# Hybrid transformer layer: delta-rule and latent attention, then routed experts

A Trainium2 kernel in Tile, and a series of changes to it. Each change is traced through the code, then its result is given.

The kernel runs one layer over 256 tokens of width 1024, carving most of its SBUF buffers by hand out of one arena tile (`Arena`) and its PSUM use out of one eight-bank tile through `bank(i)`. Attention outputs and output weights are split into high and low parts by `split` on ScalarE, VectorE and GpSimd, and `mm3` multiplies the parts on TensorE for the output projection. The expert stage walks `UNITS`: `gate_up(u)` computes the hidden activations, `transp(u)` turns them so that features lie on partitions, `down(u - 1)` projects them back, and `scatter` adds each finished pair of items into the four banks of `py`. Waits between engines are generated from tracked reads and writes. Within the expert loop TensorE and the sync queue keep the order in which the code is written.

## The inputs

The reference program's inputs, by name, type and shape:

~~~text
x: float32 [1, 256, 1024]
c: float32 [1, 1024]
positions: int32 [1, 256]
ada_w: float32 [1, 1024, 6144]
ada_b: float32 [1, 6144]
norm1_g: float32 [1, 1024]
w_in: float32 [1, 1024, 2736]
q_norm_g: float32 [1, 384]
w_q_b: float32 [1, 384, 768]
kv_norm_g: float32 [1, 256]
w_kv_b: float32 [1, 256, 1024]
mla_out_g: float32 [1, 512]
conv_w: float32 [1, 4, 1536]
A_log: float32 [1, 8]
dt_bias: float32 [1, 8]
gdn_norm_g: float32 [1, 64]
w_out: float32 [1, 1024, 1024]
norm2_g: float32 [1, 1024]
router_w: float32 [1, 1024, 32]
router_b: float32 [1, 32]
w_gate_up: float32 [1, 32, 1024, 2048]
b_gate_up: float32 [1, 32, 2048]
w_down: float32 [1, 32, 1024, 1024]
b_down: float32 [1, 32, 1024]
final_g: float32 [1024]
~~~

## The kernel

This version passes the check below. Parts that the changes do not touch are left out, as marked.

~~~python
import numpy as np
from contextlib import ExitStack
import concourse.bass as bass
import concourse.tile as tile
from concourse import mybir
from concourse._compat import with_exitstack
F32 = mybir.dt.float32
F32R = mybir.dt.float32r
I32 = mybir.dt.int32
BF16 = mybir.dt.bfloat16
AF = mybir.ActivationFunctionType
OP = mybir.AluOpType
AX = mybir.AxisListType
PSUM = bass.MemoryType.PSUM
D = 1024
T = 256
EPS = 1e-6
NE = 32
CAP = 64
BIG = 3.0e38
_COLS = {}
_n = 0
# ... lines 23 to 29 left out
NCONST = _n
# ... lines 31 to 33 left out
    def put(name, a):
        lo, hi = _COLS[name]
        c[:, lo:hi] = a.reshape(128, hi - lo)
# ... lines 37 to 104 left out
class Arena:
    def __init__(self, t, places):
        self.t, self.places, self.holes = t, list(places), []
    def add(self, t, cols):
        self.holes.append((t, 0, cols))
    def alloc(self, n, low=False):
# ... lines 111 to 113 left out
        if not fit:
            raise MemoryError(f"{n} of {sorted(h[1:] for h in self.holes)}")
        t, lo, hi = min(fit, key=lambda h: h[2] - h[1] if not low else h[1])
        at = lo if low else hi - n
        self.holes.remove((t, lo, hi))
        for h in ((t, lo, at), (t, at + n, hi)):
            if h[2] > h[1]:
                self.holes.append(h)
        return Buf(t, at, n)
    def free(self, *bufs):
        for b in bufs if not self.places else ():
            t, lo, hi = b.t, b.at, b.at + b.n
            for h in list(self.holes):
                if h[0] is t and h[2] == lo:
                    lo = h[1]
                    self.holes.remove(h)
                elif h[0] is t and h[1] == hi:
                    hi = h[2]
                    self.holes.remove(h)
            self.holes.append((t, lo, hi))
    def take(self, b):
        t, lo, hi = next(h for h in self.holes if h[0] is b.t and h[1] <= b.at and b.at + b.n <= h[2])
        self.holes.remove((t, lo, hi))
        self.holes += [h for h in ((t, lo, b.at), (t, b.at + b.n, hi)) if h[2] > h[1]]
    def room(self, n):
        return sum((h[2] - h[1]) // n for h in self.holes)
class Buf:
    def __init__(self, t, at, n):
        self.t, self.at, self.n = t, at, n
        self.ap = t[:, at:at + n]
    def __getitem__(self, k):
        return self.ap[k]
    def r(self, *a, **k):
        return self.ap.rearrange(*a, **k)
class Rot:
    def __init__(self, mem, n, bufs):
        self.b = [mem.alloc(n) for _ in range(bufs)]
        self.mem, self.i = mem, 0
    def __call__(self):
        self.i += 1
        return self.b[self.i % len(self.b)].ap
    def free(self):
        self.mem.free(*self.b)
ARENA = 34816
PLACES = [3072, 7680, 20480, 15360, 9552, 25088, 6656, 21760, 10240, 0, 26112, 28160, 17056, 31744, 22528, 23040, 32768, 4608, 19456, 5120, 13824, 11264, 512, 25088, 7680, 2560, 16384, 18432, 29440, 20480, 2048, 27136, 7168, 4608, 3584, 14336, 8192, 22528, 26112, 27136, 11264, 3584, 6656, 19456, 5632, 2048, 25088, 26624, 32256, 28160, 512, 10240, 7680, 1024, 11264, 3072, 27136, 4608, 10240, 18432, 4608, 18432, 30720, 9216, 8192, 20480, 21504, 6656, 29696, 27136, 2048, 28160, 7680, 31744, 3072, 29184, 3584, 2048, 25088, 22784, 26368, 22528, 26112, 23040, 23552, 24576, 24064]
NSLOT = 6
NSMALL = 4062
STATIC = 2
LAND = [11, 13, 12, 19, 0, 6, 9, 10, 7, 14, 15, 18, 8, 17, 16, 5, 3, 1, 2, 4]
ITEMS = [(r, 0, CAP) for r in range(STATIC)]
_kinds = {"D": [(r, h, CAP >> h) for r in range(2, 6) for h in range(2)], "A": [(r, 0, CAP) for r in range(6, 18)],
          "B": [(r, 0, CAP // 2) for r in range(18, NE)]}
for _k in "BDBADBAADBAADBABB":
    ITEMS += [_kinds[_k].pop(0) for _ in range(2)]
assert not any(_kinds.values())
UNITS = []
for _n, (_r, _, _) in enumerate(ITEMS):
    if UNITS and ITEMS[UNITS[-1][0]][0] == _r:
        UNITS[-1].append(_n)
    else:
        UNITS.append([_n])
def plan_chunks():
    use = []
    for u in range(len(UNITS) + 1):
        if u < len(UNITS):
            use += [("gu", ITEMS[UNITS[u][0]][0], k) for k in range(8)]
        if u:
            use += [("dn", ITEMS[UNITS[u - 1][0]][0], k) for k in range(4)]
    return use
@with_exitstack
def tile_hybrid_layer(ctx: ExitStack, tc: tile.TileContext, A, out: bass.AP):
    nc = tc.nc
    cst = ctx.enter_context(tc.tile_pool(name="cst", bufs=1))
    slots = ctx.enter_context(tc.tile_pool(name="slots", bufs=1))
    ps = ctx.enter_context(tc.tile_pool(name="ps", bufs=1, space=PSUM)).tile([128, 4096], F32, name="ps")
    mem = Arena(cst.tile([128, ARENA], F32, name="arena"), PLACES)
    al, fr = mem.alloc, mem.free
    def bank(i, n=1):
        return ps[:, 512 * i:512 * (i + n)]
    with tc.high_priority(offset=-15):
        class Banks:
            def __init__(self, *ids):
                self.ids, self.i = ids, 0
            def __call__(self, name=None):
                self.i += 1
                return bank(self.ids[(self.i - 1) % len(self.ids)])
        smalls = cst.tile([128, NSMALL], F32, name="smalls")
        used = [0]
    def sm(name, n):
        at = used[0]
        used[0] += n
        assert used[0] <= NSMALL
        return smalls[:, at:at + n]
    def c3(name, *shape):
        ap = sm(name, int(np.prod(shape)))
        if len(shape) == 1:
            return ap
        if len(shape) == 2:
            return ap.rearrange("p (a b) -> p a b", a=shape[0])
        return ap.rearrange("p (a b c) -> p a b c", a=shape[0], b=shape[1])
    def bcast_row(ap, n):
        return bass.AP(tensor=ap.tensor, offset=ap.offset, ap=[[0, 128], [1, n]])
    def bc(ap, *shape):
        return ap.to_broadcast([ap.shape[0]] + list(shape))
    with tc.high_priority(offset=-247):
        V, S, PE, G = nc.vector, nc.scalar, nc.tensor, nc.gpsimd
# ... lines 220 to 222 left out
    def XA(*a, **k):
        if not table:
            return S.activation(*a, **k)
        with tc.issue_after(table[-1].ins):
            return S.activation(*a, **k)
    def rstd(dst, src, scale):
        XA(dst, src, AF.Ln, bias=eps_t, scale=scale)
        XA(dst, dst, AF.Exp, scale=-0.5)
    with tc.high_priority(offset=240):
        last_hi = [None]
    def f32(ap):
        return ap.bitcast(F32)
    def mm3(o, a, b, start, stop):
        PE.matmul(o, a[0], b[0], start=start, stop=False, skip_group_check=True)
        PE.matmul(o, a[0], b[1], start=False, stop=False, skip_group_check=True)
        PE.matmul(o, a[1], b[0], start=False, stop=stop, skip_group_check=True)
    def split(hi, lo, src, eng=None):
        last_hi[0] = S.activation(hi, src, AF.Copy)
        if eng:
            for c in range(0, 1024, 256):
                c = slice(c, c + 256)
                eng.tensor_tensor(lo[:, c], src[:, c], f32(hi)[:, c], op=OP.subtract)
        else:
            V.tensor_tensor(lo, src, f32(hi), op=OP.subtract)
    cT = sm("cT", 8)
    nc.sync.dma_start(cT, A["c"])
    posi = cst.tile([128, T], I32, name="posi")
    nc.scalar.dma_start(posi, bcast_row(A["positions"], T))
    K = cst.tile([128, NCONST], F32, name="K")
    nc.scalar.dma_start(K[:, 0:129], A["consts"][:, 0:129])
    early = sm("early", 1137)
    vec, vc, dg = early[:, 0:128], early[:, 128:241], early[:, 241:497]
    pmSs = [early[:, 497:625], early[:, 625:753]]
    rw = early[:, 753:1009].rearrange("p (k e) -> p k e", k=8)
    gg, egs = early[:, 1009:1073], early[:, 1073:1137].rearrange("p (a t h) -> p a t h", a=4, t=2)
    nc.scalar.dma_start(vec, A["vec"])
    xb = al(2048)
    xt = xb.r("p (t d) -> p t d", t=2)
    for t in range(2):
        nc.sync.dma_start(xt[:, t], A["x"][t * 128:(t + 1) * 128, :])
    GR = [(0, 1), (1, 1), (2, 2), (4, 2), (6, 2)]
    def load_head(g):
# ... lines 265 to 267 left out
        for a in range(2):
# ... lines 269 to 272 left out
            b.append(w)
        for lo, hi in ((0, 1024), (1024, 1712)):
            w = al((hi - lo) * n, low=True)
            nc.sync.dma_start(w.r("p (k n) -> p k n", k=n), A["w_in"][c, lo:hi].rearrange("(k p) n -> p k n", p=128))
            b.append(w)
        return b
# ... lines 279 to 283 left out
    def kc(name):
        lo, hi = _COLS[name]
        return K[:, lo:hi]
    with tc.high_priority(offset=-35):
        ident = kc("ident")
        lt, leb, bones, tri = kc("lt"), kc("leb"), kc("bones"), kc("tri")
        cmask, le64, iota = kc("cmask"), kc("le64"), kc("iota")
        ones = sm("ones", 128)
        V.memset(ones, 1.0)
        pz = Banks(0, 1, 2, 3)
        p = pz()
        PE.transpose(p[:, 0:128], vec, ident)
        V.tensor_copy(vc, p[:, 0:113])
        n1c, n2c, qgc, kgc = vc[:, 0:8], vc[:, 8:16], vc[:, 16:19], vc[:, 19:21]
        cwc = vc[:, 21:69].rearrange("p (i m) -> p i m", i=4)
        ogc, abc = vc[:, 69:73], vc[:, 73:113]
    def sigm(dst, src):
        XA(dst, src, AF.Exp, scale=-1.0)
        XA(dst, dst, AF.Ln, bias=1.0)
        XA(dst, dst, AF.Exp, scale=-1.0)
    with tc.high_priority(offset=60):
# ... lines 305 to 319 left out
    def rotary():
        V.tensor_copy(kk, posi)
        V.tensor_scalar(ang, kk, kc("freq"), None, op0=OP.mult)
        MAGIC = 12582912.0
        V.tensor_scalar(kk, ang, 0.15915494309189535, MAGIC, op0=OP.mult, op1=OP.add)
        V.tensor_scalar(kk, kk, MAGIC, None, op0=OP.subtract)
        rem = 2.0 * np.pi
        for bits in (2.0 ** -5, 2.0 ** -13, 2.0 ** -21, None):
# ... lines 328 to 337 left out
    for q in range(4):
        p = pz()
        for dd in range(2):
            for t in range(2):
                PE.transpose(p[:, dd * 256 + t * 128:dd * 256 + t * 128 + 128],
                             xt[:, t, (2 * q + dd) * 128:(2 * q + dd + 1) * 128], ident)
        o = xT[:, 2 * q:2 * q + 2].rearrange("p k t -> p (k t)")
        if q % 2:
# ... lines 346 to 354 left out
    FS = [slots.tile([128, 2048], F32R, name=f"fs{i}", tag=f"slot{i}") for i in range(NSLOT)]
# ... lines 356 to 358 left out
    def wslot():
        turn[0] += 1
        return FS[2 + turn[0] % (NSLOT - 2)]
# ... lines 362 to 427 left out
    def load_vz(s, b):
        for w, a in zip(b, range(2)):
            nc.sync.dma_start(w.rearrange("p (k n) -> p k n", k=4),
                              A["w_in"][a * 512:(a + 1) * 512, 1712 + s * 512:2224 + s * 512].rearrange("(k p) n -> p k n", p=128))
        return b
# ... lines 433 to 440 left out
    lat = latb.r("p (t n) -> p t n", t=2)
    def conv(ac, src, m):
        S.activation(ac, src, AF.Identity, scale=cwc[:, 3, m:m + 1])
        for s in (1, 2, 3):
            V.scalar_tensor_tensor(ac[:, s:256], src[:, 0:256 - s], cwc[:, 3 - s, m:m + 1], ac[:, s:256], op0=OP.mult, op1=OP.add)
    with tc.high_priority(offset=430):
        QNb = al(2048)
        QN = QNb.r("p (m s t) -> p m s t", m=4, s=2)
# ... lines 449 to 527 left out
    def pair():
        b = al(1024)
        return b, [b[:, 0:512], b[:, 512:1024]]
    def h8(ap):
        return ap.rearrange("p (h i) -> p h i", h=8)
    def over(ap):
        return ap[:, None, :].to_broadcast([128, 8, 64])
    def along(ap, n=8):
        return ap[:, :, None].to_broadcast([ap.shape[0], n, 64])
# ... lines 537 to 561 left out
            def m4(ap):
                return ap[:, cl].rearrange("p (m i) -> p m i", m=4)
# ... lines 564 to 570 left out
    VC = VCb.r("p (m t) -> p m t", m=4)
# ... lines 572 to 576 left out
    with tc.high_priority(offset=-17):
        fr(*vwb)
        zw = load_vz(1, [slots.tile([128, 2048], F32, name=f"zs{i}", tag=f"slot{i}") for i in (2, 3)])
    with tc.high_priority(offset=-10):
        gslot = [slots.tile([128, 2048], F32, name=f"gs{i}", tag=f"slot{i}") for i in range(NSLOT - 2, NSLOT)]
# ... lines 582 to 671 left out
    def diag(o, a, b, t):
        for h in range(8):
            for r in range(4):
                rs, cl = slice(32 * r, 32 * r + 32), slice(256 * t + 32 * h, 256 * t + 32 * h + 32)
                PE.matmul(o[rs, 32 * h:32 * h + 32], a[rs, cl], b[rs, cl], start=True, stop=True, tile_position=(32 * r, 32 * r))
    for t in range(2):
        cl = slice(256 * t, 256 * t + 256)
# ... lines 679 to 685 left out
    for t in range(2):
        cl = slice(256 * t, 256 * t + 256)
        p = Gh[t]()
        for h in range(8):
            for c in range(2):
                lo, up = slice(64 * c, 64 * c + 32), slice(64 * c + 32, 64 * c + 64)
                ch = slice(256 * t + 32 * h, 256 * t + 32 * h + 32)
                PE.matmul(p[up, 32 * h:32 * h + 32], MT[t][lo, h * 64 + 32:h * 64 + 64], TNb[lo, ch], start=True, stop=True,
                          tile_position=(64 * c, 64 * c + 32))
        for c in range(2):
            up = slice(64 * c + 32, 64 * c + 64)
            S.activation(PPb[up, cl], p[up, 0:256], AF.Copy)
        p = Gh[t]()
        for h in range(8):
            for c in range(2):
                lo, up = slice(64 * c, 64 * c + 32), slice(64 * c + 32, 64 * c + 64)
                ch = slice(256 * t + 32 * h, 256 * t + 32 * h + 32)
                PE.matmul(p[lo, 32 * h:32 * h + 32], PPb[up, ch], TTb[up, ch], start=True, stop=True,
                          tile_position=(64 * c + 32, 64 * c))
        hs = slice(8 * t, 8 * t + 8)
        for r in range(4):
# ... lines 707 to 721 left out
    with tc.issue_after(inv16.ins):
        for t in range(2):
            p = vb()
            for m in range(4):
                PE.transpose(p[:, m * 128:(m + 1) * 128], VC[:, m, t * 128:(t + 1) * 128], ident)
            for q in range(2):
                V.tensor_tensor(Vt[t].rearrange("p (q m d) -> p q m d", q=2, m=4)[:, q],
# ... lines 729 to 731 left out
            for m in range(4):
                PE.transpose(p[:, m * 128:(m + 1) * 128], QN[:, m, 0, t * 128:(t + 1) * 128], ident)
            for q in range(2):
                V.tensor_tensor(Kt[t].rearrange("p (q m d) -> p q m d", q=2, m=4)[:, q],
# ... lines 736 to 746 left out
    with tc.issue_after(inv16.ins):
        for t in range(2):
            sg = tv()
            sigm(sg, pz2[t])
            V.tensor_mul(z[:, t], pz2[t], sg)
            G.tensor_tensor(z[:, t].rearrange("p (h d) -> p h d", h=8), z[:, t].rearrange("p (h d) -> p h d", h=8),
                            gg[:, None, :].to_broadcast([128, 8, 64]), op=OP.mult)
    with tc.high_priority(offset=-183):
        rowb = al(1024)
        nc.sync.dma_start(rowb[0:1], A["gt2_b"])
        gemv(2)
        fr(rowb)
        V.scalar_tensor_tensor(G2c, G2c, 1.0, n2c, op0=OP.add, op1=OP.mult)
        rw2 = c3("rw2", 8, NE)
        V.tensor_tensor(rw2, rw, G2c[:, :, None].to_broadcast([128, 8, NE]), op=OP.mult)
        p = bank(3)
    for k in range(8):
        PE.matmul(p[:, 0:NE], bc(sh2c[:, k:k + 1], 128), rw[:, k], start=k == 0, stop=k == 7)
    V.tensor_tensor(rb, rb, p[:, 0:NE], op=OP.add)
    gt2 = K[:, 129:641]
    for j in range(4):
        r = slice(64 * (j // 2), 64 * (j // 2) + 64)
        PE.matmul(p[r, j % 2 * 256:j % 2 * 256 + 256], bc(ident[:, 32 * j:32 * j + 1], 64), accs[:, 256:512], start=True, stop=True,
                  tile_position=(0, r.start))
    S.activation(gt2, p, AF.Copy)
    with tc.high_priority(offset=-70):
        TE = MT
    with tc.high_priority(offset=250):
        for t in range(2):
            V.tensor_tensor(h8(TE[t]), h8(T64[t]), along(neg_eg[:, t]), op=OP.mult)
    with tc.high_priority(offset=-235):
        ob, og, kS = XXb, [X0b.ap, X1b.ap], off
        vn = [MDb.ap] * 2
        Ss = [TNb[:, 0:256], TNb[:, 256:512]]
        St = None
    for n in range(4):
        t, c = divmod(n, 2)
        r = slice(c * 64, c * 64 + 64)
        if n:
            pks = [bank(0), bank(1)]
            for s in range(2):
                for m in range(4):
# ... lines 789 to 830 left out
    with tc.high_priority(offset=35):
        with tc.issue_after(inv16.ins):
            qhb, khb, vtb = al(2048), al(2048), al(1024)
            qh, kh = qhb.r("p (h t) -> p h t", h=8), khb.r("p (h t) -> p h t", h=8)
            vt = vtb.r("p (t n) -> p t n", t=2)
            def rope(p):
                tm = tm2()
                raw, tm = tm[:, 0:256], tm[:, 256:512]
                S.activation(raw, p[:, 0:256], AF.Copy)
                PE.matmul(p[:, 256:512], kc("rot"), raw, start=True, stop=True)
                V.tensor_mul(raw, raw, cosT)
                V.tensor_mul(tm, p[:, 256:512], sinT)
                return raw, tm
            p = M2()
            for t in range(2):
                k4 = rtb[:, t * 128:(t + 1) * 128]
                G.tensor_copy(k4.rearrange("p (c a) -> p c a", c=4), lat[:, t, None, 640:672].to_broadcast([128, 4, 32]))
                PE.transpose(p[:, t * 128:(t + 1) * 128], k4, ident)
            ra, rb_ = rope(p)
            V.tensor_tensor(kh[64:96, 0:4], ra[64:96, None, :].to_broadcast([32, 4, 256]), rb_[64:96, None, :].to_broadcast([32, 4, 256]), op=OP.add)
            for i in range(4, 8):
                G.tensor_tensor(kh[64:96, i], ra[64:96], rb_[64:96], op=OP.add)
            for m in range(4):
                for w, o, k0, nk in ((wqb, qh, 0, 3), (wkv, kh, 3, 2)):
                    p = M2()
                    for k in range(nk):
                        PE.matmul(p[:, 0:256], w[:, k, 128 * m:128 * m + 128], lT[:, k0 + k], start=k == 0, stop=k == nk - 1)
                    S.activation(o[0:64, 2 * m], p[0:64, 0:256], AF.Copy)
                    V.tensor_copy(o[0:64, 2 * m + 1], p[64:128, 0:256])
            for m in range(2):
                p = M2()
                for k in range(3):
                    PE.matmul(p[:, 0:256], wqb[:, k, 512 + 128 * m:640 + 128 * m], lT[:, k], start=k == 0, stop=k == 2)
                ra, rb_ = rope(p)
                for j in range(4):
                    rs = slice(32 * j, 32 * j + 32)
                    (V if j % 2 else G).tensor_tensor(qh[64:96, 4 * m + j], ra[rs], rb_[rs], op=OP.add)
            for t in range(2):
                p = M2()
                for k in range(2):
                    PE.matmul(p, lT[:, 3 + k, t * 128:(t + 1) * 128], wkv[:, k, 512:1024], start=k == 0, stop=k == 1)
                S.activation(vt[:, t], p, AF.Copy)
    wob = {}
    fr(hTb)
    fr(latb, lTb, rtb, csb, wqb_b, wkv_b)
    for k in (4, 5, 6, 7, 0, 1, 2, 3):
        wob[k] = al(1024)
        nc.sync.dma_start(wob[k].ap, A["w_out"][k * 128:(k + 1) * 128])
    with tc.high_priority(offset=395):
        SC = 96.0 ** -0.5
# ... lines 881 to 886 left out
    with tc.high_priority(offset=120):
        for t in range(2):
            L = 128 * (t + 1)
            for m in range(4):
                pss = sb2()[:, 0:2 * L].rearrange("p (q n) -> p q n", q=2)
                for q in range(2):
                    PE.matmul(pss[:, q], qh[0:96, 2 * m + q, t * 128:(t + 1) * 128], kh[0:96, 2 * m + q, 0:L], start=True, stop=True)
                dg = pss[:, :, L - 128:L]
                V.tensor_tensor(dg, dg, cmask[:, None, :].to_broadcast([128, 2, 128]), op=OP.add)
                mx, su = st4[:, m, 4 * t:4 * t + 2], st4[:, m, 4 * t + 2:4 * t + 4]
                V.tensor_reduce(mx, pss, axis=AX.X, op=OP.max)
                V.tensor_scalar(mx, mx, -SC, None, op0=OP.mult)
                s = sr()[:, 0:2 * L].rearrange("p (q n) -> p q n", q=2)
                for q in range(2):
                    XA(s[:, q], pss[:, q], AF.Exp, bias=mx[:, q:q + 1], scale=SC, accum_out=su[:, q:q + 1])
                V.reciprocal(su, su)
                for q in range(2):
                    V.tensor_scalar(s[:, q], s[:, q], su[:, q:q + 1], None, op0=OP.mult)
                p = bank(6)
                for q in range(2):
                    for b in range(t + 1):
                        PE.transpose(p[:, q * L + b * 128:q * L + b * 128 + 128], s[:, q, b * 128:(b + 1) * 128], ident)
                pt = ptr()[:, 0:2 * L]
                S.activation(pt, p[:, 0:2 * L], AF.Copy)
                po = bank(7)[:, m * 128:(m + 1) * 128]
                for q in range(2):
                    h = 2 * m + q
                    for b in range(t + 1):
                        PE.matmul(po[q * 64:(q + 1) * 64], vt[:, b, h * 64:(h + 1) * 64], pt[:, q * L + b * 128:q * L + b * 128 + 128],
                                  start=b == 0, stop=b == t, tile_position=(0, 64 * q))
                V.tensor_copy(oT[:, m, t * 128:(t + 1) * 128], po)
    with tc.high_priority(offset=117):
        pms = bank(4)[:, 0:256]
    for m in range(4):
        sq = tm2()
        S.activation(sq[:, 0:256], oT[:, m], AF.Square)
        PE.matmul(pms, ones, sq[:, 0:256], start=m == 0, stop=m == 3)
    rm = tm2()[:, 0:256]
    rstd(rm, pms, 1.0 / 512)
    with tc.high_priority(offset=-247):
        for m in range(4):
            V.scalar_tensor_tensor(oT[:, m], oT[:, m], ogc[:, m:m + 1], rm, op0=OP.mult, op1=OP.mult)
            split(cH[:, m], cL[:, m], oT[:, m])
    so = c3("so", 2, 8)
    with tc.high_priority(offset=-183):
        for t in range(2):
# ... lines 933 to 943 left out
                            z[:, t].rearrange("p (m q d) -> p q m d", m=4, q=2), op=OP.mult)
            p = bank(t)
            for m in range(4):
                PE.transpose(p[:, m * 128:(m + 1) * 128], on2[:, m * 128:(m + 1) * 128], ident)
            pm4 = p.rearrange("p (m t) -> p m t", m=4)
            split(cH[:, 4:8, t * 128:(t + 1) * 128], cL[:, 4:8, t * 128:(t + 1) * 128], pm4)
    pmx = [bank(0), bank(1), bank(2), bank(3)]
    def mix(dc):
        return pmx[dc // 2][:, (dc % 2) * 256:(dc % 2) * 256 + 256]
    wsp = {}
    with tc.high_priority(offset=145):
        for i in range(2, 5):
            FS[i] = slots.tile([128, 2048], F32R, name=f"fw{i}", tag=f"slot{i}")
    def addend(k, dc, start, stop):
        c = slice(dc * 128, dc * 128 + 128)
        mm3(mix(dc), (wsp[k][0][:, c], wsp[k][1][:, c]), (cH[:, k], cL[:, k]), start, stop)
    for n, k in enumerate((4, 5, 6, 7, 0, 1, 2, 3)):
        w = FS[2 + n % 3]
        split(w[:, 0:1024], w[:, 1024:2048], wob[k].ap, G if n < 4 else None)
        wsp[k] = (w[:, 0:1024], w[:, 1024:2048])
        for dc in range(8 if n < 6 else 0):
            addend(k, dc, n == 0 and dc % 2 == 0, False)
    fr(*wob.values())
    x2T = xT
    pl, pq2 = bank(4), bank(5)
    def sq4(d):
        return t2.b[d % 4 // 2][:, d % 2 * 256:d % 2 * 256 + 256]
    for dc in range(8):
        addend(2, dc, False, False)
        addend(3, dc, False, True)
        V.scalar_tensor_tensor(x2T[:, dc], mix(dc), gt1c[:, dc:dc + 1], x2T[:, dc], op0=OP.mult, op1=OP.add)
        S.activation(sq4(dc), x2T[:, dc], AF.Square)
        for o, a, b in ((pl, lambda d: rw2[:, d], lambda d: x2T[:, d]), (pq2, lambda d: ones[:, 0:32], sq4)) if dc % 4 == 3 else ():
            for d in range(dc - 3, dc + 1):
                js = slice(32 * (d % 4), 32 * (d % 4) + 32)
                PE.matmul(o[js, 0:256], a(d), b(d), start=dc < 4, stop=dc > 3, tile_position=(0, js.start))
    with tc.high_priority(offset=180):
        plS, pqS = t2()[:, 0:256], t2()[:, 0:256]
# ... lines 982 to 1006 left out
    with tc.high_priority(offset=-25):
        trib, onesb = K[:, 963:1027].bitcast(BF16), early[:, 1024:1088].bitcast(BF16)
        Mb = early[:, 1088:1120].bitcast(BF16).rearrange("p (t e) -> p t e", t=2)
        G.tensor_copy(trib, tri)
        G.tensor_copy(onesb, ones)
        v8, nm, den = c3("v8", 2, 8), sm("nm", 2), sm("den", 2)
    for t in range(2):
# ... lines 1014 to 1018 left out
    def spin(n, after, o=bank(2)):
        for _ in range(n):
            with tc.issue_after(after.ins):
                after = PE.matmul(o, ident, bgu, start=True, stop=True)
    spin(2, routed)
    V.tensor_tensor(Mb, l2, lg, op=OP.not_equal)
# ... lines 1025 to 1035 left out
    for t in range(2):
        for q in range(2):
            p = px()
            for d in range(4):
                PE.transpose(p[:, d * 128:(d + 1) * 128], x2T[:, 4 * q + d, t * 128:(t + 1) * 128], ident)
            S.activation(xt[:, t, q * 512:(q + 1) * 512], p, AF.Copy)
    fr(xTb)
    chunks, chunk = plan_chunks(), {}
    regs = {}
    def expert(r):
        if r < STATIC:
            return slice(r, r + 1)
        if r not in regs:
            regs[r] = nc.sync.value_load(idx[0:1, r:r + 1], min_val=0, max_val=NE - 1)
        return bass.ds(regs[r], 1)
    def pump(static=False):
        free = []
        while len(free) < len(chunks) and mem.room(2048) > 0 and not (static and chunks[len(free)][1] >= STATIC):
            free.append(al(2048, low=True))
        for b in [free[i] for i in LAND] if static else free:
# ... lines 1056 to 1078 left out
    for i in range(NSLOT):
        mem.add(slots.tile([128, 2048], F32, name=f"ws{i}", tag=f"slot{i}"), 2048)
    pump(static=True)
    PW, XT = pwb.rearrange("p (t n) -> p t n", t=2), xgb.r("p (k n) -> p k n", k=8)
    ACT = {}
    oh = ohb.rearrange("p (t n) -> p t n", t=2)
    def hot(eng, o, r, half, w, twice, sc):
        for t in range(2):
            at = (posB if half else pos)[:, t, r:r + 1] if r >= STATIC else pw[:, t, 0, r:r + 1]
# ... lines 1088 to 1092 left out
    def cols_of(n):
        at = ITEMS[n - 1][2] if n % 2 else 0
        return slice(at, at + ITEMS[n][2])
    def places(b, eng):
        for i, (r, half, w) in enumerate(ITEMS[2 * b:2 * b + 2]):
            if eng is V:
                hot(V, oh[:, :, cols_of(2 * b + i)], r, half, w, False, r2t)
            else:
                hot(G, PW[:, :, i * CAP:(i + 1) * CAP], r, half, w, True, (wr if r >= STATIC else W)[:, :, r:r + 1])
    def fetch(k, o, n):
        for t in range(2):
            PE.matmul(o, xt[:, t, k * 128:(k + 1) * 128], oh[:, t, 0:n], start=t == 0, stop=t == 1)
    def fetched(k, o, n):
        S.activation(XT[:, k, 0:n], o, AF.Identity, bias=sh2c[:, k:k + 1], scale=G2c[:, k:k + 1])
    def gather(b):
        n = cols_of(2 * b + 1).stop
        p = [pb("pgx"), pb("pgx")]
        for f in (fetch, fetched):
            for k in range(8):
                f(k, p[k // 4][:, k % 4 * n:k % 4 * n + n], n)
# ... lines 1113 to 1120 left out
    def bufs_of(u, n):
        return mt2b if n > UNITS[u][0] else mt2
    def gate_up(u, before=lambda k: None, after=lambda k: None):
        e, parts = ITEMS[UNITS[u][0]][0], []
        for n in UNITS[u]:
            m = ITEMS[n][2]
            pgu, nj = [pb("pgate"), pb("pup")] if m == CAP else [pb("pgu")], 128 // m
            parts.append((n, m, pgu, [(pgu[j // nj][j % nj * m:j % nj * m + m, :], j % nj * m) for j in range(4)]))
        for n, m, _, o in parts:
            for j in range(4):
                r = slice(32 * j, 32 * j + 32)
                PE.matmul(o[j][0], bc(permr[r, e:e + 1] if e >= STATIC else ident[r, 32 * j + e:32 * j + e + 1], m), bgu[r],
                          start=True, stop=False, tile_position=(32 * j, o[j][1]))
        for k in range(8):
            before(k)
            w = chunk["gu", e, k]
            for n, m, _, o in parts:
                for j in range(4):
                    PE.matmul(o[j][0], XT[:, k, cols_of(n)], w[:, j * 512:(j + 1) * 512], start=False, stop=k == 7, tile_position=(0, o[j][1]))
            fr(w)
            after(k)
            pump()
        for n, m, pgu, _ in parts:
            ACT[n] = swiglu(pgu, bufs_of(u, n)) if m == CAP else swiglu([pgu[0][0:64], pgu[0][64:128]], bufs_of(u, n), rows=64)
    def transp(u):
        for n in UNITS[u]:
            p, m = pb("pat"), 2 * ITEMS[n][2]
            for k in range(4):
                PE.transpose(p[:, k * m:(k + 1) * m], ACT[n][:, k * 128:(k + 1) * 128], ident[0:m, 0:m])
            at = bufs_of(u, n)[3][:, 0:4 * m]
            S.activation(at, p[:, 0:4 * m], AF.Copy)
            ACT[n] = at
            if n % 2:
                if pending:
                    scatter(pending.pop())
                p = pb("ppw")
                for t in range(2):
                    PE.transpose(p[:, t * 128:(t + 1) * 128], PW[:, t], ident)
                S.activation(pwt, p[:, 0:256], AF.Copy)
    def down(u):
        e, parts = ITEMS[UNITS[u][0]][0], []
        for n in UNITS[u]:
            m = ITEMS[n][2]
            parts.append((n, m, CAP // m, pb("pdn"), ACT[n].rearrange("p (q h s) -> p q h s", q=4, h=2)))
        for k in range(4):
            w = chunk["dn", e, k]
            for n, m, na, p, at in parts:
                for f in (2 * k, 2 * k + 1):
                    h, q = divmod(f, 4)
                    for b in range(2):
                        c = b * 64 + f % na * m
                        PE.matmul(p[c:c + m, :], at[:, q, h], w.r("p (a n) -> p a n", a=2)[:, f % 2, b * 512:(b + 1) * 512],
                                  start=f < na, stop=f >= 8 - na, tile_position=(0, c))
            fr(w)
            pump()
        for n, _, _, p, _ in parts:
            for b in range(2):
                r = slice(b * 64, b * 64 + 64)
                V.tensor_mul(yr[b][n % 2 * 64:n % 2 * 64 + 64], p[r], gt2[r])
    pending, started = [], []
    def scatter(b):
        started.append(b)
        for t in range(2):
            for b in range(2):
                PE.matmul(py[t][b], pwt[:, t * 128:(t + 1) * 128], yr[b], start=len(started) == 1, stop=False, skip_group_check=True)
    def blocks():
        mr = c3("mr", 2, NE)
        V.tensor_scalar(mr, pos, 0.0, None, op0=OP.is_ge)
        yield
        po = pb("poff")
        for t in range(2):
            PE.matmul(po[0:NE, 0:1], mr[:, t], ones[:, 0:1], start=t == 0, stop=t == 1)
        nbt, nb = sm("nbt", 4), sm("nb", 1)
        V.tensor_tensor(nbt[0:NE], po[0:NE, 0:1].to_broadcast([NE, 4]), kc("thr")[0:NE], op=OP.is_gt)
        V.tensor_reduce(nb[0:NE], nbt[0:NE], axis=AX.X, op=OP.add)
        yield
        PE.matmul(po[:, 64:64 + NE], bc(nb[0:NE], 128), tri[0:NE, 0:NE], start=True, stop=True)
        PE.matmul(po[:, 128:128 + NE], bc(nb[0:NE], 128), leb[0:NE, 0:NE], start=True, stop=True)
        bfrom, bto = sm("bfrom", NE), sm("bto", NE)
        V.tensor_copy(bfrom, po[:, 64:64 + NE])
        V.tensor_copy(bto, po[:, 128:128 + NE])
        kb, ob, slot1 = c3("kb", 2, NE), c3("ob", 2, NE), c3("slot1", 2, NE)
        V.tensor_tensor(slot1, pos, kc("base")[:, None, :].to_broadcast([128, 2, NE]), op=OP.subtract)
        V.tensor_scalar(mr, slot1, 0.0, None, op0=OP.is_ge)
        V.tensor_scalar(kb, slot1, 64.0, None, op0=OP.is_ge)
        for k in (128.0, 192.0):
            V.scalar_tensor_tensor(kb, slot1, k, kb, op0=OP.is_ge, op1=OP.add)
        V.scalar_tensor_tensor(slot1, kb, -64.0, slot1, op0=OP.mult, op1=OP.add)
        V.tensor_scalar(slot1, slot1, 1.0, None, op0=OP.add)
        V.tensor_tensor(ob, kb, bfrom[:, None, :].to_broadcast([128, 2, NE]), op=OP.add)
        V.tensor_scalar(ob, ob, 1.0, None, op0=OP.add)
        V.tensor_tensor(ob, ob, mr, op=OP.mult)
        V.tensor_scalar(ob, ob, 1.0, None, op0=OP.subtract)
        brank, boh, bexp = sm("brank", 1), sm("boh", NE), sm("bexp", 1)
        e = slice(0, NE)
        V.tensor_scalar(boh[e], bto[e], kc("ecol")[e], 0.0, op0=OP.is_le, op1=OP.add, accum_out=brank[e])
        V.tensor_scalar(boh[e], iota[e, 0:NE], brank[e], None, op0=OP.is_equal)
        PE.matmul(po[e, 192:192 + NE], bc(kc("ecol")[e], NE), perm[e], start=True, stop=True)
        V.tensor_tensor(boh[e], boh[e], po[e, 192:192 + NE], op=OP.mult)
        V.tensor_reduce(bexp[e], boh[e], axis=AX.X, op=OP.add)
        yield
        PE.matmul(po[0:1, 256:256 + NE], bexp[e], ident[e, e], start=True, stop=True)
        bidx = cst.tile([1, NE + 1], I32, name="bidx")
        V.tensor_copy(bidx[:, 0:NE], po[0:1, 256:256 + NE])
        V.tensor_copy(bidx[:, NE:NE + 1], bto[0:1, NE - 1:NE])
        ctr = sm("ctr", 1)
        V.memset(ctr, 0.0)
        over.extend((bfrom, bto, ob, slot1, bidx, ctr))
        yield
    NI = len(ITEMS)
    def ranks():
        V.scalar_tensor_tensor(krow, pq[:, 0:NE], 64.0, kc("krow"), op0=OP.mult, op1=OP.add)
        V.scalar_tensor_tensor(kcol[0:NE], pq[0:NE, NE:NE + 1], 64.0, kc("kcol")[0:NE], op0=OP.mult, op1=OP.add)
        V.tensor_scalar(junk[0:NE], krow[0:NE], kcol[0:NE], 0.0, op0=OP.is_gt, op1=OP.add, accum_out=rank[0:NE])
        V.tensor_scalar(perm[0:NE], iota[0:NE, 0:NE], rank[0:NE], None, op0=OP.is_equal)
        yield
        pi = bank(2)
        PE.matmul(pi[0:1, 0:NE], kc("ecol")[0:NE], perm[0:NE], start=True, stop=True)
        V.tensor_copy(idx, pi[0:1, 0:NE])
        yield
    krow, kcol = sm("krow", NE), sm("kcol", 1)
    junk, rank, perm = sm("junk", NE), sm("rank", 1), sm("perm", NE)
    idx = cst.tile([1, NE], I32, name="idx")
    def weights():
        V.tensor_scalar(nm, v8[:, :, 0], -1.0, None, op0=OP.mult)
        for t in range(2):
            S.activation(W[:, t], lg[:, t], AF.Exp, bias=nm[:, t:t + 1])
            V.scalar_tensor_tensor(W[:, t], W[:, t], 1.0, M[:, t], op0=OP.mult, op1=OP.mult, accum_out=den[:, t:t + 1])
            V.reciprocal(den[:, t:t + 1], den[:, t:t + 1])
# ... lines 1250 to 1258 left out
    pg = [pb("pgx"), pb("pgx")]
    def fetch1(k):
        o = pg[k % 2][:, k // 2 * 128:k // 2 * 128 + 128]
        fetch(k, o, 128)
        fetched(k, o, 128)
    def before(k):
        if k < 6:
            fetch1(k + 2)
        if k == 0:
            next(ranking)
    def by_rank():
        pT = pb("ppwT")
        pr = pT[:, 256:512]
        for t in range(2):
            PE.transpose(pT[0:2 * NE, t * 128:(t + 1) * 128], pw[:, t].rearrange("p a e -> p (a e)"), ident)
        V.tensor_copy(pwT[0:2 * NE], pT[0:2 * NE, 0:256])
        S.activation(pwT[3 * NE:4 * NE], pT[NE:2 * NE, 0:256], AF.Copy)
        for b in range(2):
            V.tensor_tensor(bd[b], bd[b], gt2[NE + 64 * b:2 * NE + 64 * b], op=OP.mult)
        PE.matmul(pr[:, 128:128 + NE], kc("rep")[0:NE], perm[0:NE], start=True, stop=True)
        V.tensor_copy(permr, pr[:, 128:128 + NE])
        V.tensor_tensor(perm2[0:2 * NE].rearrange("p (a r) -> p a r", a=2), permr[0:2 * NE, None, :].to_broadcast([2 * NE, 2, NE]),
                        kc("half")[0:2 * NE, :, None].to_broadcast([2 * NE, 2, NE]), op=OP.mult)
        yield
        for t in range(2):
            PE.matmul(pr[:, t * 64:(t + 1) * 64], pwT[0:2 * NE, t * 128:(t + 1) * 128], perm2[0:2 * NE], start=True, stop=True)
        prv = pr[:, 0:128].rearrange("p (t a r) -> p a t r", t=2, a=2)
        V.tensor_scalar(pos, prv[:, 0], 1.0, None, op0=OP.subtract)
        V.tensor_copy(wr, prv[:, 1])
        V.tensor_scalar(posB, pos, -float(CAP), None, op0=OP.add)
        yield
    pwT, perm2, permr = sm("pwT", 256), sm("perm2", 2 * NE), sm("permr", NE)
    pos, wr, posB = c3("pos", 2, NE), c3("wr", 2, NE), c3("posB", 2, NE)
    py = [[bank(2 * t + b) for b in range(2)] for t in range(2)]
    def bias():
        for t in range(2):
            for b in range(2):
                PE.matmul(py[t][b], pwT[NE + 64 * b:2 * NE + 64 * b, t * 128:(t + 1) * 128], bd[b], start=False, stop=False, skip_group_check=True)
    def gain(k):
        if k == 0:
            fg.extend([al(1024), al(1024)])
            nc.sync.dma_start(fg[1][0:1], A["final_g"])
    fg, over = [], []
    ranking, ranked, blocking = ranks(), by_rank(), blocks()
    NU = len(UNITS)
    with tc.manual_schedule(engines={mybir.EngineType.PE, mybir.EngineType.SP}):
        fetch1(0)
        fetch1(1)
        for u in range(NU):
            b = UNITS[u][-1] // 2
            def between(k):
                if u == 0:
                    before(k)
                if u == 1 and k == 1:
                    transp(0)
                if u == 1 and k in (2, 5):
                    next(ranked)
                if u == 3 and k == 4:
                    bias()
                if u == 4 and k in (1, 3, 5, 7):
                    next(blocking)
                if pending and k == 1:
                    scatter(pending.pop())
            def behind(k):
                if u == 0 and k == 0:
                    next(ranking)
                if UNITS[u][0] == NI - 4:
                    gain(k)
            gate_up(u, between, behind)
            if UNITS[u][-1] % 2 and b + 1 < NI // 2:
                places(b + 1, V)
                gather(b + 1)
            if u:
                down(u - 1)
                if UNITS[u - 1][-1] % 2:
                    pending.append(b)
            if u:
                transp(u)
            if UNITS[u][-1] % 2 and b + 1 < NI // 2:
                places(b + 1, G)
            if u == NU - 3:
                for b in range(2):
                    p = pb("pfg")
                    PE.matmul(p, ones[0:1], fg[1][0:1, b * 512:(b + 1) * 512], start=True, stop=True)
                    S.activation(fg[0][:, b * 512:(b + 1) * 512], p, AF.Copy)
                for t in range(2):
                    for b in range(2):
                        PE.matmul(py[t][b], ident, xt[:, t, b * 512:(b + 1) * 512], start=False, stop=False, skip_group_check=True)
    bfrom, bto, ob, slot1, bidx, ctr = over
    fgb, gtl = fg[0].ap, fg[1][:, 0:512]
    ots, fin = [al(1024) for _ in range(2)], al(1040)
    ss3, rs = fin[:, 1024:1030].rearrange("p (t k) -> p t k", t=2), fin[:, 1030:1032]
    GROUPS = [(0, 512), (512, 256), (768, 256)]
    for c0, n in GROUPS:
        for b in range(2):
            h, c = divmod(c0 + b * n // 2, 512)
# ... lines 1355 to 1362 left out
    def gained(g):
        c0, n = GROUPS[g]
        c = slice(c0, c0 + n)
        V.tensor_tensor(ots[0][:, c], ps[:, c], fgb[:, c], op=OP.mult)
        (G if g < 2 else V).tensor_tensor(ots[1][:, c], ots[1][:, c], fgb[:, c], op=OP.mult)
    def store():
        V.tensor_reduce(rs, ss3, axis=AX.X, op=OP.add)
        rstd(rs, rs, 1.0 / D)
        gained(2)
        for t, c0, n in ((1, 0, 512), (0, 0, 512), (0, 512, 512), (1, 512, 256), (1, 768, 256)):
            o = ots[t][:, c0:c0 + n]
            if t and c0 < 768:
                S.activation(o, o, AF.Copy, scale=rs[:, t:t + 1])
            else:
                V.tensor_scalar(o, o, rs[:, t:t + 1], None, op0=OP.mult)
        for eng, t, c0 in ((nc.sync, 0, 0), (nc.sync, 0, 512), (nc.scalar, 1, 0), (nc.sync, 1, 512)):
            eng.dma_start(out[t * 128:(t + 1) * 128, c0:c0 + 512], ots[t][:, c0:c0 + 512])
    at, ml = ACT[NI - 1].rearrange("p (q h s) -> p q h s", q=4, h=2), ITEMS[-1][2]
    na = CAP // ml
    with tc.manual_schedule(engines={mybir.EngineType.Activation}):
        S.activation(ss3[:, 0, 0:1], ACT[NI - 1][:, 0:1], AF.Square)
        S.preload_act_table_set("natural_log_exp_and_others")
        def down4(g):
# ... lines 1386 to 1389 left out
            for f in range(8):
                h, q = divmod(f, 4)
                w = wb[f // nf].r("p (a n) -> p a n", a=nf)[:, f % nf]
                for b in range(2):
                    o = b * 64 + f % na * ml
                    PE.matmul(p[o:o + ml, 0:n], at[:, q, h], w[:, b * n:(b + 1) * n], start=f < na, stop=f >= 8 - na, tile_position=(0, o))
            for b in range(2):
                r = slice(b * 64, b * 64 + 64)
# ... lines 1398 to 1489 left out
def kernel(**inputs):
# ... lines 1491 to 1494 left out
    for name, a in layout(**inputs).items():
        arrays[f"in_{name}_dram"] = a
        aps[name] = nc.dram_tensor(f"in_{name}_dram", a.shape, mybir.dt.from_np(a.dtype), kind="ExternalInput").ap()
    o = nc.dram_tensor("out_0_dram", (T, D), F32, kind="ExternalOutput").ap()
# ... lines 1499 to 1503 left out
~~~

## The check

Each version is built for the chip and then run in the instruction-level simulator with its race detector on. The run must end, and the outputs must be finite and agree with the reference within bounds. A version can fail by a data race (a PSUM bank conflict among them), a semaphore race, a deadlock, NaN or inf, wrong values, a read of memory that it has not written, or a refusal by the build. The simulator fills memory that was never written with NaN and refuses most reads of bytes that still belong to an earlier tile. Tile gives a tile its slot at its first write; tiles of one tag take their slots in the order in which the code first writes them, while other ready work may be reordered; a deadlock over slots is found when the kernel is built.

## Change 1, to the kernel above

~~~diff
--- before.py
+++ after.py
@@ -238,12 +238,7 @@
         PE.matmul(o, a[1], b[0], start=False, stop=stop, skip_group_check=True)
     def split(hi, lo, src, eng=None):
         last_hi[0] = S.activation(hi, src, AF.Copy)
-        if eng:
-            for c in range(0, 1024, 256):
-                c = slice(c, c + 256)
-                eng.tensor_tensor(lo[:, c], src[:, c], f32(hi)[:, c], op=OP.subtract)
-        else:
-            V.tensor_tensor(lo, src, f32(hi), op=OP.subtract)
+        (eng or V).tensor_tensor(lo, src, f32(hi), op=OP.subtract)
     cT = sm("cT", 8)
     nc.sync.dma_start(cT, A["c"])
     posi = cst.tile([128, T], I32, name="posi")
@@ -766,8 +761,8 @@
     gt2 = K[:, 129:641]
     for j in range(4):
         r = slice(64 * (j // 2), 64 * (j // 2) + 64)
-        PE.matmul(p[r, j % 2 * 256:j % 2 * 256 + 256], bc(ident[:, 32 * j:32 * j + 1], 64), accs[:, 256:512], start=True, stop=True,
-                  tile_position=(0, r.start))
+        PE.matmul(p[r, j % 2 * 256:j % 2 * 256 + 256], ones[32 * j:32 * j + 1, 0:64], accs[32 * j:32 * j + 1, 256:512], start=True, stop=True,
+                  tile_position=(32 * j, r.start))
     S.activation(gt2, p, AF.Copy)
     with tc.high_priority(offset=-70):
         TE = MT
@@ -847,9 +842,9 @@
                 G.tensor_copy(k4.rearrange("p (c a) -> p c a", c=4), lat[:, t, None, 640:672].to_broadcast([128, 4, 32]))
                 PE.transpose(p[:, t * 128:(t + 1) * 128], k4, ident)
             ra, rb_ = rope(p)
-            V.tensor_tensor(kh[64:96, 0:4], ra[64:96, None, :].to_broadcast([32, 4, 256]), rb_[64:96, None, :].to_broadcast([32, 4, 256]), op=OP.add)
-            for i in range(4, 8):
-                G.tensor_tensor(kh[64:96, i], ra[64:96], rb_[64:96], op=OP.add)
+            for i, eng in enumerate((V, G)):
+                eng.tensor_tensor(kh[64:96, 4 * i:4 * i + 4], ra[64:96, None, :].to_broadcast([32, 4, 256]),
+                                  rb_[64:96, None, :].to_broadcast([32, 4, 256]), op=OP.add)
             for m in range(4):
                 for w, o, k0, nk in ((wqb, qh, 0, 3), (wkv, kh, 3, 2)):
                     p = M2()
@@ -959,7 +954,7 @@
         mm3(mix(dc), (wsp[k][0][:, c], wsp[k][1][:, c]), (cH[:, k], cL[:, k]), start, stop)
     for n, k in enumerate((4, 5, 6, 7, 0, 1, 2, 3)):
         w = FS[2 + n % 3]
-        split(w[:, 0:1024], w[:, 1024:2048], wob[k].ap, G if n < 4 else None)
+        split(w[:, 0:1024], w[:, 1024:2048], wob[k].ap, G if n < 4 else V)
         wsp[k] = (w[:, 0:1024], w[:, 1024:2048])
         for dc in range(8 if n < 6 else 0):
             addend(k, dc, n == 0 and dc % 2 == 0, False)
~~~

The change makes each split() subtraction one instruction, writes kh[64:96] with one V and one G add, and builds gt2 from one-row matmuls at row tiles 32 * j. Two things are to be checked: whether the one-row matmuls put row 32 * j of accs in its own quarter of bank(3) without disturbing each other, and whether every lo column is written before mm3 reads it.

All four matmuls write `p = bank(3)`. For j = 0 and j = 1, `r` is partitions 0 to 63, with columns 0:256 and 256:512. `ones[32 * j:32 * j + 1, 0:64]` times `accs[32 * j:32 * j + 1, 256:512]` gives the right row in its own quarter. Their operands start at partitions 0 and 32, so the two are on row tiles 0 and 32, which `tile_position=(32 * j, r.start)` only names.

They are issued back to back on PE, and no other engine reads `p` between them and `S.activation(gt2, p, AF.Copy)`. The Trainium skill (TensorE: Matmul & The Clock Gate) states that matmuls on distinct row tiles run concurrently, starting about 4 ns apart. The Trainium skill (PSUM — Partial Sum Buffer) states that different row tiles must not write one bank and quadrant together, an error from 4 fp32 columns up. Here 256 columns stream into bank 3, partitions 0 to 63, from both tiles at once. Issue order does not separate them, so the writes collide.

`(eng or V).tensor_tensor(lo, src, f32(hi), op=OP.subtract)` spans all of `lo`, and `mm3` waits for it as a tracked read. That place holds.

Verdict: it fails with a data race.

Result: the version failed with a data race.

~~~text
PsumBankConflict: PSUM bank conflict (core 0): PE WRITE(ps_64) and the earlier PE WRITE(ps_64) both use PSUM bank 3, partitions 0-31, and nothing orders them: the earlier instruction is PE instruction #1091 and engine PE is only synchronized with PE instructions through #1089. PSUM collision: two Tensor Engine matmuls from different row tiles (stationary operands at SBUF partitions 0 and 32, tiling mode 32x64) write the same PSUM bank quadrant (partitions 0-63 and 0-63) without ordering. The PE array runs different row tiles of one tiling mode concurrently; on trn2 this is NRT error 1004 (PSUM_COLLISION) at 4 or more fp32 columns per matmul and silently wrong sums at 1-2 columns. Order the two with a semaphore wait, or put them on different banks. (neuron-cc's scheduler fences such pairs, in a pass concourse does not run; Tile serializes the accesses to each PSUM bank.)
[cut]
~~~

## Change 2, to the kernel above

~~~diff
--- before.py
+++ after.py
@@ -1309,12 +1309,8 @@
             def between(k):
                 if u == 0:
                     before(k)
-                if u == 1 and k == 1:
-                    transp(0)
-                if u == 1 and k in (2, 5):
+                if u == 1 and k in (1, 4):
                     next(ranked)
-                if u == 3 and k == 4:
-                    bias()
                 if u == 4 and k in (1, 3, 5, 7):
                     next(blocking)
                 if pending and k == 1:
@@ -1325,6 +1321,8 @@
                 if UNITS[u][0] == NI - 4:
                     gain(k)
             gate_up(u, between, behind)
+            if u == 1:
+                bias()
             if UNITS[u][-1] % 2 and b + 1 < NI // 2:
                 places(b + 1, V)
                 gather(b + 1)
@@ -1332,8 +1330,7 @@
                 down(u - 1)
                 if UNITS[u - 1][-1] % 2:
                     pending.append(b)
-            if u:
-                transp(u)
+            transp(u)
             if UNITS[u][-1] % 2 and b + 1 < NI // 2:
                 places(b + 1, G)
             if u == NU - 3:
~~~

The change calls transp(u) for every unit after its gate_up, moves the next(ranked) steps to k 1 and 4, and calls bias() after gate_up(1) instead of within unit 3. Two things are to be checked: whether what bias() adds to py is still there after the first scatter() with start=True, and whether pwT and bd are final when bias() reads them.

Items 0 to 3 have ranks 0, 1, 18 and 19, so units 0 to 3 hold one item each. `pending.append(b)` needs `UNITS[u - 1][-1] % 2`, which is first true at u = 2, after `down(1)`. `transp(2)` handles an even item and scatters nothing, so the first `scatter` runs in unit 3 at k == 1. There `start=len(started) == 1` is true for one matmul into each `py[t][b]`, covering 128 partitions and 512 columns of banks 0 to 3.

`bias()` now runs after `gate_up(1)`, two units earlier, and the call in unit 3 is deleted. The Trainium skill (PSUM — Partial Sum Buffer) states that a first matmul clears the written bits and overwrites its outputs. All four banks therefore lose the bias sums.

`bias()` reads `pwT` rows 32:64 and 96:128 and `bd[b]`. The first step of `by_rank` writes all of these at k == 1 of unit 1, before `gate_up(1)` returns, so they are final. The output lacks the expert biases that `bias()` adds.

Verdict: it gives wrong values.

Result: the version gave wrong values.

~~~text
output 0 (1, 256, 1024): relative error 5.734e-02 (under 2e-2 is asked for); farthest at (0, 31, 396): -1.8642284870147705 for -2.421875476837158
~~~

## Change 3, to the kernel above

~~~diff
--- before.py
+++ after.py
@@ -238,12 +238,7 @@
         PE.matmul(o, a[1], b[0], start=False, stop=stop, skip_group_check=True)
     def split(hi, lo, src, eng=None):
         last_hi[0] = S.activation(hi, src, AF.Copy)
-        if eng:
-            for c in range(0, 1024, 256):
-                c = slice(c, c + 256)
-                eng.tensor_tensor(lo[:, c], src[:, c], f32(hi)[:, c], op=OP.subtract)
-        else:
-            V.tensor_tensor(lo, src, f32(hi), op=OP.subtract)
+        (eng or V).tensor_tensor(lo, src, f32(hi), op=OP.subtract)
     cT = sm("cT", 8)
     nc.sync.dma_start(cT, A["c"])
     posi = cst.tile([128, T], I32, name="posi")
@@ -847,9 +842,9 @@
                 G.tensor_copy(k4.rearrange("p (c a) -> p c a", c=4), lat[:, t, None, 640:672].to_broadcast([128, 4, 32]))
                 PE.transpose(p[:, t * 128:(t + 1) * 128], k4, ident)
             ra, rb_ = rope(p)
-            V.tensor_tensor(kh[64:96, 0:4], ra[64:96, None, :].to_broadcast([32, 4, 256]), rb_[64:96, None, :].to_broadcast([32, 4, 256]), op=OP.add)
-            for i in range(4, 8):
-                G.tensor_tensor(kh[64:96, i], ra[64:96], rb_[64:96], op=OP.add)
+            for i, eng in enumerate((V, G)):
+                eng.tensor_tensor(kh[64:96, 4 * i:4 * i + 4], ra[64:96, None, :].to_broadcast([32, 4, 256]),
+                                  rb_[64:96, None, :].to_broadcast([32, 4, 256]), op=OP.add)
             for m in range(4):
                 for w, o, k0, nk in ((wqb, qh, 0, 3), (wkv, kh, 3, 2)):
                     p = M2()
@@ -959,7 +954,7 @@
         mm3(mix(dc), (wsp[k][0][:, c], wsp[k][1][:, c]), (cH[:, k], cL[:, k]), start, stop)
     for n, k in enumerate((4, 5, 6, 7, 0, 1, 2, 3)):
         w = FS[2 + n % 3]
-        split(w[:, 0:1024], w[:, 1024:2048], wob[k].ap, G if n < 4 else None)
+        split(w[:, 0:1024], w[:, 1024:2048], wob[k].ap, G if n < 4 else V)
         wsp[k] = (w[:, 0:1024], w[:, 1024:2048])
         for dc in range(8 if n < 6 else 0):
             addend(k, dc, n == 0 and dc % 2 == 0, False)
@@ -1325,6 +1320,8 @@
                 if UNITS[u][0] == NI - 4:
                     gain(k)
             gate_up(u, between, behind)
+            if u == 1:
+                bias()
             if UNITS[u][-1] % 2 and b + 1 < NI // 2:
                 places(b + 1, V)
                 gather(b + 1)
@@ -1332,8 +1329,7 @@
                 down(u - 1)
                 if UNITS[u - 1][-1] % 2:
                     pending.append(b)
-            if u:
-                transp(u)
+            transp(u)
             if UNITS[u][-1] % 2 and b + 1 < NI // 2:
                 places(b + 1, G)
             if u == NU - 3:
~~~

The change merges the split() subtractions and the kh adds, adds a bias() call after gate_up(1), and calls transp(u) for every u, keeping the calls inside between. Two things are to be checked: whether ACT[0] has been transposed exactly once when down(0) reads it, and whether py holds the bias() contribution exactly once after the scatters.

The unconditional `transp(u)` runs `transp(0)` after `gate_up(0)`. Item 0 has width 64, so m is 128: four 128 by 128 blocks are transposed, copied into `bufs_of(u, n)[3][:, 0:4 * m]`, and `ACT[n] = at` records that buffer. In unit 1 the line `if u == 1 and k == 1:` still calls `transp(0)`.

The second call reads the already transposed `ACT[0]`, turns the same four blocks back, and writes them over the same 512 columns. `gate_up` had put token rows on partitions, so token rows are there again. `down(0)` follows `gate_up(1)` and contracts over partitions, multiplying token rows against weight rows. Both layouts are 128 by 512, so nothing objects, and item 0 puts wrong rows into `yr`, which `scatter` writes to `py`.

The early `bias()` adds into banks 0 to 3 in unit 1. The first `scatter`, in unit 3 at k == 1, has `start=len(started) == 1` true and overwrites it. `bias()` at k == 4 then adds once with `start=False`. That place holds; `ACT[0]` makes the output wrong.

Verdict: it gives wrong values.

Result: the version gave wrong values.

~~~text
output 0 (1, 256, 1024): relative error 4.198e-02 (under 2e-2 is asked for); farthest at (0, 243, 821): 2.3546719551086426 for 0.9550468325614929
~~~

## Change 4, to the kernel above

~~~diff
--- before.py
+++ after.py
@@ -238,12 +238,7 @@
         PE.matmul(o, a[1], b[0], start=False, stop=stop, skip_group_check=True)
     def split(hi, lo, src, eng=None):
         last_hi[0] = S.activation(hi, src, AF.Copy)
-        if eng:
-            for c in range(0, 1024, 256):
-                c = slice(c, c + 256)
-                eng.tensor_tensor(lo[:, c], src[:, c], f32(hi)[:, c], op=OP.subtract)
-        else:
-            V.tensor_tensor(lo, src, f32(hi), op=OP.subtract)
+        (eng or V).tensor_tensor(lo, src, f32(hi), op=OP.subtract)
     cT = sm("cT", 8)
     nc.sync.dma_start(cT, A["c"])
     posi = cst.tile([128, T], I32, name="posi")
@@ -847,9 +842,9 @@
                 G.tensor_copy(k4.rearrange("p (c a) -> p c a", c=4), lat[:, t, None, 640:672].to_broadcast([128, 4, 32]))
                 PE.transpose(p[:, t * 128:(t + 1) * 128], k4, ident)
             ra, rb_ = rope(p)
-            V.tensor_tensor(kh[64:96, 0:4], ra[64:96, None, :].to_broadcast([32, 4, 256]), rb_[64:96, None, :].to_broadcast([32, 4, 256]), op=OP.add)
-            for i in range(4, 8):
-                G.tensor_tensor(kh[64:96, i], ra[64:96], rb_[64:96], op=OP.add)
+            for i, eng in enumerate((V, G)):
+                eng.tensor_tensor(kh[64:96, 4 * i:4 * i + 4], ra[64:96, None, :].to_broadcast([32, 4, 256]),
+                                  rb_[64:96, None, :].to_broadcast([32, 4, 256]), op=OP.add)
             for m in range(4):
                 for w, o, k0, nk in ((wqb, qh, 0, 3), (wkv, kh, 3, 2)):
                     p = M2()
@@ -959,7 +954,7 @@
         mm3(mix(dc), (wsp[k][0][:, c], wsp[k][1][:, c]), (cH[:, k], cL[:, k]), start, stop)
     for n, k in enumerate((4, 5, 6, 7, 0, 1, 2, 3)):
         w = FS[2 + n % 3]
-        split(w[:, 0:1024], w[:, 1024:2048], wob[k].ap, G if n < 4 else None)
+        split(w[:, 0:1024], w[:, 1024:2048], wob[k].ap, G if n < 4 else V)
         wsp[k] = (w[:, 0:1024], w[:, 1024:2048])
         for dc in range(8 if n < 6 else 0):
             addend(k, dc, n == 0 and dc % 2 == 0, False)
~~~

The change makes each split() subtraction a single instruction, passes V explicitly for later weights, and writes kh[64:96] with one four-head add on V and one on G. Two things are to be checked: whether the two broadcast adds together write all eight heads of kh with ra plus rb_, and whether the single G subtraction fills all 1024 columns of lo before mm3 reads them.

`enumerate((V, G))` yields i = 0 with V and i = 1 with G, so the outputs are `kh[64:96, 0:4]` and `kh[64:96, 4:8]`: eight heads, each written once. Both inputs are broadcast to [32, 4, 256], so every head receives `ra[64:96]` plus `rb_[64:96]`. `rope` returns two halves of one `tm2()` buffer. Its `raw` half is the moving operand of `PE.matmul(p[:, 256:512], kc("rot"), raw, start=True, stop=True)`, so the buffer is in SBUF, where G may read. Both inputs start at partition 64, one quadrant. The writers are `V.tensor_mul` lines, and the tracked reads make both adds wait for them.

For n < 4, `lo` is `w[:, 1024:2048]` and `src` is `wob[k].ap`, 1024 columns each. One G subtraction walks all 1024 after `S.activation(hi, src, AF.Copy)`, a tracked dependency. `addend` slices 128 columns for dc 0 to 7, which ends at 1024, and its read of `wsp[k][1]` waits for the whole G instruction. At n = 3, `FS[2]` is rewritten only after the n = 0 matmuls have read it. `(eng or V)` with V is V.

Verdict: it passes the check.

Result: the version passed the check.
